# A change to a kernel

A Trainium2 kernel in Tile. Each change is traced through the code before it is run; then its result is given, and at the end why.

## The inputs

From the reference program:

~~~python
D_MODEL = 2048
BATCH = 1
SEQ = 256
DEPTH = 1
MEM_LEN = 256
EPS = 1e-6
MLSTM_HEADS = 4
MLSTM_QK = 128
MLSTM_V = 256
MLSTM_CHUNK = 64
CONV_WIDTH = 4
HGRN_HEADS = 8
HGRN_DK = 128
HGRN_DV = 128
HGRN_CHUNK = 16
XATTN_HEADS = 4
XATTN_HEAD_DIM = D_MODEL // XATTN_HEADS
D_FF = 5632
MLSTM_QK_W = MLSTM_HEADS * MLSTM_QK
MLSTM_V_W = MLSTM_HEADS * MLSTM_V
HGRN_K_W = HGRN_HEADS * HGRN_DK
HGRN_V_W = HGRN_HEADS * HGRN_DV
SPLIT_SIZES = (MLSTM_QK_W, MLSTM_QK_W, MLSTM_V_W, MLSTM_V_W, MLSTM_HEADS, MLSTM_HEADS,
               HGRN_K_W, HGRN_K_W, HGRN_V_W, HGRN_V_W, D_MODEL, D_MODEL)
D_IN = (2 * MLSTM_QK_W + 2 * MLSTM_V_W + 2 * MLSTM_HEADS + 2 * HGRN_K_W + 2 * HGRN_V_W + 2 * D_MODEL)
kernel_name = 'hybrid_mlstm_hgrn2_macaron_block'
~~~

The reference program's inputs, by name, type and shape:

~~~text
x: float32 [1, 256, 2048]
mem: float32 [1, 256, 2048]
norm_ffn1: float32 [1, 2048]
ffn1_w1: float32 [1, 2048, 5632]
ffn1_w3: float32 [1, 2048, 5632]
ffn1_w2: float32 [1, 5632, 2048]
norm_mix: float32 [1, 2048]
w_in: float32 [1, 2048, 11272]
mlstm_conv_w: float32 [1, 4, 1024]
mlstm_conv_b: float32 [1, 1024]
mlstm_ig_bias: float32 [1, 4]
mlstm_fg_bias: float32 [1, 4]
mlstm_head_norm: float32 [1, 1024]
hgrn_lb_logits: float32 [2, 1024]
hgrn_head_norm: float32 [1, 1024]
w_proj_m: float32 [1, 1024, 2048]
w_proj_h: float32 [1, 1024, 2048]
w_out: float32 [1, 2048, 2048]
norm_xattn: float32 [1, 2048]
norm_mem: float32 [1, 2048]
xattn_wq: float32 [1, 2048, 2048]
xattn_wkv: float32 [1, 2048, 4096]
xattn_wo: float32 [1, 2048, 2048]
norm_ffn2: float32 [1, 2048]
ffn2_w1: float32 [1, 2048, 5632]
ffn2_w3: float32 [1, 2048, 5632]
ffn2_w2: float32 [1, 5632, 2048]
norm_final: float32 [2048]
~~~

## The kernel

This version passes the check below.

~~~python
from collections import deque
from contextlib import ExitStack
import numpy as np
import concourse.bacc as bacc
import concourse.bass as bass
import concourse.tile as tile
from concourse import mybir
from concourse._compat import with_exitstack
from concourse.bass_utils import run_bass_kernel_spmd
F32 = mybir.dt.float32
F32R = mybir.dt.float32r
AF = mybir.ActivationFunctionType
ALU = mybir.AluOpType
AX = mybir.AxisListType
PSUM = bass.MemoryType.PSUM
P = 128
T = 256
D = 2048
DFF = 5632
EPS = 1e-6
NEG = -1.0e30
LEVELS = (1, 2, 4, 8, 16, 32, 64)
QK_SCALE = 128 ** -0.5
C_ID, C_ONE, C_LE, C_GT, C_M0, C_M1, C_LV = 0, 128, 256, 384, 512, 641, 898
C_END = C_LV + 64 * len(LEVELS)
ROWS = [
    ("norm_ffn1", 16), ("norm_mix", 16), ("norm_xattn", 16), ("norm_mem", 16), ("norm_ffn2", 16),
    ("mlstm_head_norm", 8), ("hgrn_head_norm", 8), ("hgrn_lb_logits", 16),
    ("mlstm_conv_b", 8),
    ("mlstm_conv_w", 32),
]
def constants():
    c = np.zeros((P, C_END), np.float32)
    r = np.arange(P)[:, None]
    s = np.arange(P)[None, :]
    c[:, C_ID:C_ID + P] = r == s
    c[:, C_ONE:C_ONE + P] = 1.0
    c[:, C_LE:C_LE + P] = r <= s
    c[:, C_GT:C_GT + P] = r > s
    c[:, C_M0:C_M0 + P] = np.where(s > r, NEG, 0.0)
    c[:, C_M1 + 129:C_M1 + 257] = np.where(s > r, NEG, 0.0)
    for i, l in enumerate(LEVELS):
        same = (r // (2 * l)) == (s // (2 * l))
        right = np.flatnonzero((s[0] // l) % 2 == 1)
        c[:, C_LV + i * 64:C_LV + (i + 1) * 64] = (same & ((r // l) % 2 == 0))[:, right]
    return c
class Sub:
    def __init__(self, unit, index, mm):
        self.unit, self.index, self.mm = unit, index, mm
        self.hi = self.lo = None
class Unit:
    def __init__(self, wap, row0, nk, n0, n, nsub):
        self.wap, self.row0, self.nk, self.n0, self.n, self.nsub = wap, row0, nk, n0, n, nsub
        self.raw = None
class Block:
    SPLIT_AHEAD = 3
    LOAD_AHEAD = 9
    def __init__(self, ctx, tc, a, out):
        self.tc, self.nc, self.a, self.out = tc, tc.nc, a, out
        pool = lambda name, bufs, **kw: ctx.enter_context(tc.tile_pool(name=name, bufs=bufs, **kw))
        self.const = pool("const", 1)
        self.xp = pool("xp", 1)
        self.wraw = pool("wraw", 5)
        self.whi = pool("whi", 4)
        self.wlo = pool("wlo", 4)
        self.s4 = pool("s4", 22)
        self.s2 = pool("s2", 4)
        self.small = pool("small", 4)
        self.acc = pool("acc", 4, space=PSUM)
        self.tr = pool("tr", 4, space=PSUM)
        self.steps = []
        self.now = 0
        self.timed = []
        self.bg = deque()
        self.uid = 0
    def nm(self, s):
        self.uid += 1
        return f"{s}_{self.uid}"
    def t4(self, shape, dtype=F32, name="t"):
        return self.s4.tile(shape, dtype, name=self.nm(name), tag="s4")
    def t2(self, shape, dtype=F32, name="t"):
        return self.s2.tile(shape, dtype, name=self.nm(name), tag="s2")
    def sm(self, n, name="sm", tag=None, bufs=None):
        kw = {} if bufs is None else {"bufs": bufs}
        return self.small.tile([P, n], F32, name=self.nm(name), tag=tag or f"sm{n}", **kw)
    def ps(self, shape, name="ps"):
        return self.tr.tile(shape, F32, name=self.nm(name), tag="tr")
    def pacc(self, shape, name="pa"):
        return self.acc.tile(shape, F32, name=self.nm(name), tag="acc")
    def do(self, fn):
        self.steps.append(fn)
    def after(self, ticks, fn):
        self.timed.append((self.now + ticks, fn))
    def tick(self):
        self.now += 1
        due = [f for t, f in self.timed if t <= self.now]
        self.timed = [(t, f) for t, f in self.timed if t > self.now]
        for f in due:
            f()
        if self.bg:
            self.bg.popleft()()
    def flush(self, bg=True):
        while self.timed:
            due, self.timed = self.timed, []
            for _, f in sorted(due, key=lambda x: x[0]):
                f()
        while bg and self.bg:
            self.bg.popleft()()
    def load(self, u, parts=1):
        if u.raw is None:
            u.raw = self.wraw.tile([P, u.nk, u.n], F32, name=self.nm("wr"), tag="wr")
            src = u.wap[u.row0:u.row0 + u.nk * P, u.n0:u.n0 + u.n].rearrange("(k p) n -> p k n", p=P)
            step = u.nk // parts
            for k in range(0, u.nk, step):
                self.nc.sync.dma_start(u.raw[:, k:k + step, :], src[:, k:k + step, :])
    def split(self, s):
        if s.hi is not None:
            return
        u = s.unit
        self.load(u)
        nk = u.nk // u.nsub
        raw = u.raw[:, s.index * nk:(s.index + 1) * nk, :]
        s.hi = self.whi.tile([P, nk, u.n], F32R, name=self.nm("wh"), tag="wh")
        s.lo = self.wlo.tile([P, nk, u.n], F32R, name=self.nm("wl"), tag="wl")
        self.nc.scalar.copy(s.hi, raw)
        self.nc.vector.tensor_sub(s.lo, raw, s.hi.bitcast(F32))
    def run(self):
        subs = [s for s in self.steps if isinstance(s, Sub)]
        i = 0
        for st in self.steps:
            if not isinstance(st, Sub):
                st()
                continue
            for s in subs[i:i + self.LOAD_AHEAD + 1]:
                self.load(s.unit)
            for s in subs[i:i + self.SPLIT_AHEAD + 1]:
                self.split(s)
            st.mm(st.hi, st.lo)
            self.tick()
            i += 1
        self.flush()
    def gemm_nat(self, ops, wap, n0, n, evac, kts=None, row0=0, late=0):
        nc = self.nc
        box = {}
        pairs = ops
        nkt = 4 * len(pairs) if kts is None else kts
        def mm_for(k0, nk):
            def mm(hi, lo, ts=(0, 1)):
                if k0 == 0:
                    box["ps"] = [self.pacc([P, n]) for _ in range(2)]
                if k0 >= nkt - 2 * late and len(ts) == 2:
                    ts = (0,)
                    box.setdefault("late", []).append(lambda: mm(hi, lo, (1,)))
                for j in range(nk):
                    kt = k0 + j
                    xh, xl = pairs[kt // 4]
                    for t in ts:
                        sl = slice(t * P, (t + 1) * P)
                        a_h, a_l = xh[:, kt % 4, sl], xl[:, kt % 4, sl]
                        o = box["ps"][t]
                        nc.tensor.matmul(o, a_h, hi[:, j, :], start=(kt == 0), stop=False)
                        nc.tensor.matmul(o, a_h, lo[:, j, :], start=False, stop=False)
                        nc.tensor.matmul(o, a_l, hi[:, j, :], start=False, stop=(kt == nkt - 1))
            return mm
        for k0 in range(0, nkt, 4):
            u = Unit(wap, row0 + k0 * P, 4, n0, n, 2)
            for q in range(2):
                self.steps.append(Sub(u, q, mm_for(k0 + 2 * q, 2)))
        if not late:
            self.do(lambda: evac(box["ps"]))
            return
        def finish():
            evac(box["ps"], (0,))
            for f in box["late"]:
                f()
            evac(box["ps"], (1,))
        self.do(finish)
    def gemm_tr(self, ops, wap, n0, evac):
        nc = self.nc
        box = {}
        nkt = 4 * len(ops)
        def mm_for(k0, nk):
            def mm(hi, lo):
                if k0 == 0:
                    box["ps"] = [self.pacc([P, T]) for _ in range(2)]
                for j in range(nk):
                    kt = k0 + j
                    xh, xl = ops[kt // 4][0][:, kt % 4, :], ops[kt // 4][1][:, kt % 4, :]
                    for c in range(2):
                        sl = slice(c * P, (c + 1) * P)
                        o = box["ps"][c]
                        nc.tensor.matmul(o, hi[:, j, sl], xh, start=(kt == 0), stop=False)
                        nc.tensor.matmul(o, hi[:, j, sl], xl, start=False, stop=False)
                        nc.tensor.matmul(o, lo[:, j, sl], xh, start=False, stop=(kt == nkt - 1))
            return mm
        for k0 in range(0, nkt, 8):
            u = Unit(wap, k0 * P, 8, n0, 256, 2)
            for q in range(2):
                self.steps.append(Sub(u, q, mm_for(k0 + 4 * q, 4)))
        self.do(lambda: evac(box["ps"]))
    def turn(self, src, gain, dst, halves=(0, 1)):
        nc = self.nc
        hi, lo = dst
        for h in halves:
            ps = self.ps([P, 2, T])
            for j in range(2):
                for t in range(2):
                    c = (2 * h + j) * P
                    nc.tensor.transpose(ps[:, j, t * P:(t + 1) * P], src(t)[:, c:c + P], self.ident)
            if gain is None:
                nc.scalar.copy(hi[:, 2 * h:2 * h + 2, :], ps)
                nc.vector.tensor_sub(lo[:, 2 * h:2 * h + 2, :], ps, hi[:, 2 * h:2 * h + 2, :].bitcast(F32))
            else:
                for j in range(2):
                    k = 2 * h + j
                    g = gain[:, k:k + 1]
                    nc.scalar.activation(hi[:, k, :], ps[:, j, :], AF.Copy, scale=g)
                    nc.vector.scalar_tensor_tensor(
                        lo[:, k, :], in0=ps[:, j, :], scalar=g, in1=hi[:, k, :].bitcast(F32),
                        op0=ALU.mult, op1=ALU.subtract)
    def pair(self):
        return (self.t4([P, 4, T], F32R, "oh"), self.t4([P, 4, T], F32R, "ol"))
    def turn_later(self, src, gain, dst, ticks=1):
        self.after(ticks, lambda: self.turn(src, gain, dst, (0,)))
        self.after(ticks + 1, lambda: self.turn(src, gain, dst, (1,)))
    def turn_on_vector(self, src, gain, dst, ticks=1):
        nc = self.nc
        box = {}
        sv = src.rearrange("p t (k j c) -> p t k j c", k=4, j=4)
        def blocks(i):
            if i == 0:
                box["t"] = self.t4([P, 4, T], name="tt")
            dv = box["t"].rearrange("p k (t i c) -> p t k i c", t=2, i=4)
            for j in range(4):
                nc.vector.transpose(dv[32 * j:32 * j + 32, :, :, i, :], sv[32 * i:32 * i + 32, :, :, j, :])
        def parts():
            hi, lo = dst
            tt = box["t"]
            if gain is None:
                nc.scalar.copy(hi, tt)
                nc.vector.tensor_sub(lo, tt, hi.bitcast(F32))
                return
            for k in range(4):
                g = gain[:, k:k + 1]
                nc.scalar.activation(hi[:, k, :], tt[:, k, :], AF.Copy, scale=g)
                nc.vector.scalar_tensor_tensor(lo[:, k, :], in0=tt[:, k, :], scalar=g, in1=hi[:, k, :].bitcast(F32),
                                               op0=ALU.mult, op1=ALU.subtract)
        for i in range(4):
            self.after(ticks + i, lambda i=i: blocks(i))
        self.after(ticks + 4, parts)
    def setup(self):
        nc, a = self.nc, self.a
        c = self.const.tile([P, C_END], F32, name="cst")
        sl = lambda o, n=P: c[:, o:o + n]
        self.ident, self.ones = sl(C_ID), sl(C_ONE)
        self.le, self.gt = sl(C_LE), sl(C_GT)
        self.m0, self.m1 = sl(C_M0, 129), sl(C_M1, 257)
        self.lv, at = [], C_LV
        for l in LEVELS:
            self.lv.append(sl(at, 64))
            at += 64
        self.mhalf = self.const.tile([P, 8], F32, name="mhalf")
        cols = self.const.tile([P, sum(n for _, n in ROWS)], F32, name="cols")
        self.col, groups, at = {}, [], 0
        for name, n in ROWS:
            if len(groups) < 2 or at + n - groups[-1][0][1] > P:
                groups.append([])
            groups[-1].append((name, at, n))
            self.col[name] = cols[:, at:at + n]
            at += n
        self.stages = []
        def load(group):
            st = self.const.tile([P, P], F32, name=self.nm("stage"))
            first = group[0][1]
            for name, o, n in group:
                src = a[name]
                dims = " ".join("abc"[:len(src.shape)])
                src = src.rearrange(f"{dims} -> ({dims})")
                nc.scalar.dma_start(st[o - first:o - first + n, :], src.rearrange("(k p) -> k p", p=P))
            end = group[-1][1] + group[-1][2]
            def turn():
                ps = self.ps([P, P])
                n = end - first
                nc.tensor.transpose(ps[:, :n], st[:n, :], self.ident[:n, :n])
                nc.vector.tensor_copy(cols[:, first:end], ps[:, :n])
            return turn
        nc.scalar.dma_start(self.ident, a["consts"][:, :P])
        turn_first = load(groups[0])
        nc.vector.memset(self.mhalf, -0.5)
        def rest():
            nc.scalar.dma_start(c[:, P:], a["consts"][:, P:])
            turns = [load(g) for g in groups[1:]]
            self.gbias = self.const.tile([P, 8], F32, name="gbias")
            nc.scalar.dma_start(self.gbias[:, 0:4], a["mlstm_ig_bias"][0].partition_broadcast(P))
            nc.scalar.dma_start(self.gbias[:, 4:8], a["mlstm_fg_bias"][0].partition_broadcast(P))
            def finish():
                for t in turns:
                    t()
                self.lower_bounds()
            self.after(4, finish)
        self.after(12, rest)
        return turn_first
    def lower_bounds(self):
        nc = self.nc
        l0, l1 = self.col["hgrn_lb_logits"][:, 0:8], self.col["hgrn_lb_logits"][:, 8:16]
        w = self.const.tile([P, 5, 8], F32, name="lbw")
        self.lb = self.const.tile([P, 8], F32, name="lb")
        self.oml = self.const.tile([P, 8], F32, name="oml")
        nc.vector.tensor_max(w[:, 0], l0, l1)
        nc.vector.tensor_sub(w[:, 1], l0, w[:, 0])
        nc.vector.tensor_sub(w[:, 2], l1, w[:, 0])
        nc.scalar.activation(w[:, 1:3], w[:, 1:3], AF.Exp)
        nc.vector.tensor_add(w[:, 3], w[:, 1], w[:, 2])
        nc.vector.reciprocal(w[:, 3], w[:, 3])
        nc.vector.tensor_mul(w[:, 1], w[:, 1], w[:, 3])
        nc.vector.tensor_mul(w[:, 2], w[:, 2], w[:, 3])
        nc.vector.tensor_add(w[:, 4], w[:, 1], w[:, 2])
        nc.vector.tensor_sub(self.lb, w[:, 4], w[:, 1])
        nc.vector.tensor_scalar(self.oml, self.lb, -1.0, 1.0, op0=ALU.mult, op1=ALU.add)
    def load_x(self):
        nc = self.nc
        self.x = [self.xp.tile([P, 2, 512], F32, name=f"x{c}") for c in range(4)]
        units = []
        for st in self.steps:
            if isinstance(st, Sub) and st.unit not in units:
                units.append(st.unit)
            if len(units) == 3:
                break
        for c in range(4):
            src = self.a["x"][0][:, c * 512:(c + 1) * 512].rearrange("(t p) n -> p t n", p=P)
            if c == 0:
                for t in range(2):
                    nc.sync.dma_start(self.x[c][:, t, :], src[:, t, :])
            else:
                nc.sync.dma_start(self.x[c], src)
            if c < 3:
                self.load(units[c], parts=2 if c == 0 else 1)
    def rstd_of(self, ss, n, dim):
        nc = self.nc
        ms = self.sm(n, "ms")
        nc.vector.tensor_scalar(ms, ss, 1.0 / dim, EPS, op0=ALU.mult, op1=ALU.add)
        r = self.sm(n, "rstd", tag=f"rstd{n}")
        nc.gpsimd.tensor_tensor(r, ms, self.mhalf[:, :n], op=ALU.pow)
        return r
    def squares(self, src, ss_col):
        junk = self.t2([P, 512], name="junk")
        self.nc.scalar.activation(junk[:, :src.shape[-1]], src, AF.Square, accum_out=ss_col)
    class Norm:
        pass
    def norm_begin(self, gain):
        n = self.Norm()
        n.ss = self.small.tile([P, 2, 4], F32, name=self.nm("ss"), tag="ss")
        n.gain = None if gain is None else self.col[gain]
        n.ops = [None] * 4
        n.count = 0
        return n
    def norm_chunk(self, n, c, ticks=1):
        if n.gain is not None:
            n.ops[c] = self.pair()
            g = n.gain[:, 4 * c:4 * c + 4]
            if c < 3:
                self.turn_on_vector(self.x[c], g, n.ops[c], ticks)
            else:
                self.turn_later(lambda t: self.x[c][:, t, :], g, n.ops[c], ticks)
        self.squares_of(n, c)
    def squares_of(self, n, c):
        for t in range(2):
            self.squares(self.x[c][:, t, :], n.ss[:, t, c:c + 1])
        n.count += 1
        if n.count == 4:
            s = self.sm(2, "sst")
            self.nc.vector.tensor_reduce(s, n.ss, axis=AX.X, op=ALU.add)
            n.rstd = self.rstd_of(s, 2, D)
    def add_to_x(self, c, ps, scale, norm, ts=(0, 1)):
        nc = self.nc
        for t in ts:
            xs = self.x[c][:, t, :]
            if scale == 1.0:
                nc.vector.tensor_add(xs, ps[t], xs)
            else:
                nc.vector.scalar_tensor_tensor(xs, in0=ps[t], scalar=scale, in1=xs, op0=ALU.mult, op1=ALU.add)
        if norm is not None:
            norm()
    def ffn(self, norm, w1, w3, w2, chunk_done, end=False):
        nc = self.nc
        ops = LazyOps(lambda: norm().ops)
        for f0, f1 in ((0, 6), (6, 11)):
            us = [None] * (f1 - f0)
            for f in range(f0, f1):
                box = {}
                def evac_a(ps, box=box):
                    box["s"] = self.t4([P, 2, 512], name="sil")
                    for t in range(2):
                        nc.scalar.activation(box["s"][:, t, :], ps[t], AF.Silu, scale=norm().rstd[:, t:t + 1])
                def evac_b(ps, box=box, f=f, us=us, f0=f0):
                    s = box["s"]
                    for t in range(2):
                        nc.vector.scalar_tensor_tensor(
                            s[:, t, :], in0=ps[t], scalar=norm().rstd[:, t:t + 1], in1=s[:, t, :],
                            op0=ALU.mult, op1=ALU.mult)
                    us[f - f0] = self.pair()
                    self.turn_on_vector(s, None, us[f - f0])
                self.gemm_nat(ops, w1, f * 512, 512, evac_a)
                self.gemm_nat(ops, w3, f * 512, 512, evac_b)
            for c in range(4):
                last = f1 == 11
                def evac(ps, ts=(0, 1), c=c, last=last):
                    done = (lambda: chunk_done(c, ts)) if end else (lambda: chunk_done(c))
                    self.add_to_x(c, ps, 0.5, done if last else None, ts)
                self.gemm_nat(LazyOps(lambda us=us: us, f1 - f0), w2, c * 512, 512, evac, row0=f0 * 512,
                              late=4 if end and last and c == 3 else 0)
    def row_scale(self, n):
        nc = self.nc
        d = self.t2([P, 2, P], name="dg")
        ps = self.ps([P, T])
        for t in range(2):
            nc.vector.tensor_scalar(d[:, t, :], self.ident, n.rstd[:, t:t + 1], None, op0=ALU.mult)
            nc.tensor.matmul(ps[:, t * P:(t + 1) * P], self.ones, d[:, t, :], start=True, stop=True)
        self.R = self.const.tile([P, T], F32, name="rowscale")
        nc.vector.tensor_copy(self.R, ps)
    def mixer(self, norm, chunk_done):
        nc, a = self.nc, self.a
        w = a["w_in"][0]
        ops = LazyOps(lambda: norm().ops)
        H = [dict(), dict()]
        M = {}
        self.Y = {"h": [None] * 2, "m": [None] * 2}
        def start():
            self.row_scale(norm())
        first = [True]
        def scaled(dst, ps):
            if first[0]:
                start()
                first[0] = False
            nc.vector.tensor_mul(dst, ps, self.R)
        for g in range(4):
            b, hh = g // 2, 2 * (g % 2)
            def evac_f(ps, b=b, hh=hh):
                if hh == 0:
                    H[b]["f"] = self.t4([P, 4, T], name="f")
                for c in range(2):
                    scaled(H[b]["f"][:, hh + c, :], ps[c])
            def evac_q(ps, b=b, hh=hh):
                if hh == 0:
                    H[b]["q"] = self.t4([P, 4, T], name="q")
                for c in range(2):
                    scaled(H[b]["q"][:, hh + c, :], ps[c])
                if hh == 2:
                    self.hgrn_levels(H[b], b)
            self.gemm_tr(ops, w, 4104 + g * 256, evac_f)
            self.gemm_tr(ops, w, 3080 + g * 256, evac_q)
        def nat_evac(box, key, j, func=None, n=512):
            def evac(ps):
                r = norm().rstd
                box[key][j] = self.t4([P, 2, n], name=key)
                for t in range(2):
                    nc.scalar.activation(box[key][j][:, t, :], ps[t], func or AF.Copy, scale=r[:, t:t + 1])
            return evac
        HB = {"v": [None] * 2, "g": [None] * 2}
        for j in range(2):
            self.gemm_nat(ops, w, 5128 + 512 * j, 512, nat_evac(HB, "v", j))
        for j in range(2):
            self.gemm_nat(ops, w, 6152 + 512 * j, 512, nat_evac(HB, "g", j, AF.Silu))
        self.do(lambda: [self.bg.extend(self.hgrn_out(H[b], HB, b)) for b in range(2)])
        MO = [None] * 2
        def evac_o(j):
            def evac(ps):
                r = norm().rstd
                if j == 0:
                    for i in range(2):
                        MO[i] = self.t4([P, 2, 512], name="mo")
                lo = 344 * j
                hi = min(lo + 344, 1024)
                for i in range(2):
                    s, e = max(lo, 512 * i), min(hi, 512 * (i + 1))
                    if s < e:
                        for t in range(2):
                            nc.scalar.activation(MO[i][:, t, s - 512 * i:e - 512 * i], ps[t][:, s - lo:e - lo],
                                                 AF.Sigmoid, scale=r[:, t:t + 1])
                if j == 2:
                    gs = self.small.tile([P, 2, 8], F32, name=self.nm("gs"), tag="gs")
                    for t in range(2):
                        nc.vector.scalar_tensor_tensor(
                            gs[:, t, :], in0=ps[t][:, 336:344], scalar=r[:, t:t + 1], in1=self.gbias,
                            op0=ALU.mult, op1=ALU.add)
                    M["gates"] = gs
                    self.bg.extend(self.mlstm_weights(M))
            return evac
        for j in range(3):
            self.gemm_nat(ops, w, 2048 + 344 * j, 344, evac_o(j))
        for key, base in (("q", 0), ("k", 512)):
            for g in range(2):
                def evac_c(ps, key=key, g=g, base=base):
                    if g == 0:
                        M[key] = self.t4([P, 4, T], name="m" + key)
                    for c in range(2):
                        raw = self.t2([P, 3 + T], name="cv")
                        nc.vector.memset(raw[:, 0:3], 0.0)
                        scaled(raw[:, 3:], ps[c])
                        h = 2 * g + c
                        ch = base // P + h
                        self.bg.append(lambda raw=raw, h=h, ch=ch: self.conv(raw, M[key][:, h, :], ch))
                self.gemm_tr(ops, w, base + g * 256, evac_c)
        self.do(lambda: self.bg.extend(self.mlstm_scores(M)))
        MV = {"v": [None] * 2}
        for j in range(2):
            self.gemm_nat(ops, w, 1024 + 512 * j, 512, nat_evac(MV, "v", j))
        self.do(lambda: self.bg.extend(self.mlstm_out(M, MV, MO)))
        merged = [None] * 4
        G = {}
        for c in range(4):
            for key, base in (("gm", 7176), ("gh", 9224)):
                def evac_g(ps, key=key):
                    r = norm().rstd
                    G[key] = self.t4([P, 2, 512], name=key)
                    for t in range(2):
                        nc.scalar.activation(G[key][:, t, :], ps[t], AF.Sigmoid, scale=r[:, t:t + 1])
                self.gemm_nat(ops, w, base + 512 * c, 512, evac_g)
            if c == 0:
                self.do(lambda: self.flush())
            def evac_m(ps):
                for t in range(2):
                    nc.vector.tensor_mul(G["gm"][:, t, :], ps[t], G["gm"][:, t, :])
            def evac_h(ps, c=c):
                gm, gh = G["gm"], G["gh"]
                for t in range(2):
                    nc.vector.tensor_mul(gh[:, t, :], ps[t], gh[:, t, :])
                    nc.vector.tensor_add(gm[:, t, :], gm[:, t, :], gh[:, t, :])
                merged[c] = self.pair()
                if c < 3:
                    self.turn_on_vector(gm, None, merged[c])
                else:
                    self.turn_later(lambda t: gm[:, t, :], None, merged[c])
            self.gemm_nat(LazyOps(lambda: self.Y["m"], 2), a["w_proj_m"][0], 512 * c, 512, evac_m)
            self.gemm_nat(LazyOps(lambda: self.Y["h"], 2), a["w_proj_h"][0], 512 * c, 512, evac_h)
        for c in range(4):
            def evac(ps, c=c):
                self.add_to_x(c, ps, 1.0, lambda: chunk_done(c))
            self.gemm_nat(LazyOps(lambda: merged, 4), a["w_out"][0], 512 * c, 512, evac)
    def hgrn_levels(self, h, b):
        nc = self.nc
        S = {}
        flat = lambda t: t.rearrange("p h t -> p (h t)")
        def compact(l):
            S["qt", l] = self.t2([P, 512], name="qt")
            return S["qt", l]
        def prep_f():
            f = h["f"]
            nc.scalar.activation(f, f, AF.Sigmoid)
            for i in range(4):
                hd = 4 * b + i
                nc.vector.tensor_scalar(f[:, i, :], f[:, i, :], self.oml[:, hd:hd + 1], self.lb[:, hd:hd + 1],
                                        op0=ALU.mult, op1=ALU.add)
        def prep_k():
            S["k"] = self.t4([P, 4, T], name="k")
            nc.vector.tensor_scalar(S["k"], h["f"], 1.0, -QK_SCALE, op0=ALU.subtract, op1=ALU.mult)
            nc.scalar.activation(h["q"], h["q"], AF.Silu)
            qt = compact(1)
            nc.vector.tensor_mul(qt.rearrange("p (n l) -> p n l", l=1), halves(h["q"], 1)[1], halves(h["f"], 1)[1])
        def prep_g():
            nc.vector.tensor_scalar_max(h["f"], h["f"], 2.0 ** -60)
            S["pre"] = self.t4([P, 4, T], name="pre")
            nc.scalar.activation(S["pre"], h["f"], AF.Ln)
            S["suf"] = self.t4([P, 4, T], name="suf")
            nc.gpsimd.memset(S["suf"], 0.0)
            S["kt"] = self.t4([P, 4, T], name="kt")
            nc.vector.tensor_copy(S["kt"], S["k"])
            S["at"] = self.t4([P, 2, 4, P], name="at")
            h["at"] = S["at"]
        def halves(t, l):
            v = flat(t).rearrange("p (n two l) -> p n two l", two=2, l=l)
            return v[:, :, 0, :], v[:, :, 1, :]
        def diag():
            for j in range(2):
                ps = self.ps([P, 4, P])
                sl = slice(j * P, (j + 1) * P)
                for i in range(4):
                    nc.tensor.matmul(ps[:, i, :], S["k"][:, i, sl], h["q"][:, i, sl], start=True, stop=True)
                nc.vector.tensor_mul(S["at"][:, j], ps, self.ident.unsqueeze(1).broadcast_to([P, 4, P]))
        def pick(i):
            l = LEVELS[i]
            kt, qt = S["k"] if l == 1 else S["kt"], S["qt", l]
            ps = self.ps([P, 2, 4, 64])
            for j in range(2):
                for g in range(4):
                    nc.tensor.matmul(ps[:, j, g, :], kt[:, g, j * P:(j + 1) * P],
                                     qt[:, g * P + j * 64:g * P + j * 64 + 64], start=True, stop=True)
            msk = self.lv[i].bitcast(mybir.dt.int32).rearrange("p (n l) -> p n l", l=l)
            n = 64 // l
            for j in range(2):
                dst = S["at"][:, j].rearrange("p g (n two l) -> p g n two l", two=2, l=l)[:, :, :, 1, :]
                nc.vector.copy_predicated(dst, msk.unsqueeze(1).broadcast_to([P, 4, n, l]),
                                          ps[:, j].rearrange("p g (n l) -> p g n l", l=l))
        def merge(l):
            pl, pr = halves(S["pre"], l)
            sl, _ = halves(S["suf"], l)
            n = 1024 // (2 * l)
            nc.vector.tensor_add(sl, sl, pr[:, :, l - 1:l].broadcast_to([P, n, l]))
            nc.vector.tensor_add(pr, pr, pl[:, :, l - 1:l].broadcast_to([P, n, l]))
        def decay(l):
            _, pr = halves(S["pre"], l)
            sl, _ = halves(S["suf"], l)
            _, qr = halves(h["q"], l)
            kl, _ = halves(S["k"], l)
            qo = compact(l).rearrange("p (n l) -> p n l", l=l)
            ko, _ = halves(S["kt"], l)
            n = 1024 // (2 * l)
            ek = self.t2([P, n, l], name="ek")
            nc.scalar.activation(qo, pr, AF.Exp)
            nc.scalar.activation(ek, sl, AF.Exp)
            nc.vector.tensor_mul(qo, qo, qr)
            nc.vector.tensor_mul(ko, kl, ek)
        def cross():
            ps = self.ps([P, 4, P])
            for i in range(4):
                nc.tensor.matmul(ps[:, i, :], S["kt"][:, i, 0:P], S["qt", 128][:, i * P:(i + 1) * P], start=True, stop=True)
            h["ax"] = self.small.tile([P, 4, P], F32, name=self.nm("ax"), tag="ax", bufs=2)
            nc.scalar.copy(h["ax"], ps)
        ths = [prep_f, prep_k, prep_g, diag, lambda: pick(0)]
        for i, l in enumerate(LEVELS):
            ths.append(lambda l=l: merge(l))
            ths.append(lambda l=l: decay(2 * l))
            ths.append((lambda i=i: pick(i + 1)) if i + 1 < len(LEVELS) else cross)
        self.bg.extend(ths)
    def hgrn_out(self, h, hb, b):
        nc = self.nc
        def one(t):
            ps = self.ps([P, 4, P])
            for i in range(4):
                v = [hb["v"][b][:, s, i * P:(i + 1) * P] for s in range(2)]
                if t == 0:
                    nc.tensor.matmul(ps[:, i, :], h["at"][:, 0, i, :], v[0], start=True, stop=True)
                else:
                    nc.tensor.matmul(ps[:, i, :], h["ax"][:, i, :], v[0], start=True, stop=False)
                    nc.tensor.matmul(ps[:, i, :], h["at"][:, 1, i, :], v[1], start=False, stop=True)
            sq = self.t2([P, 4, P], name="hsq")
            nc.scalar.activation(sq, ps, AF.Square)
            ss = self.sm(4, "hss")
            nc.vector.tensor_reduce(ss, sq, axis=AX.X, op=ALU.add)
            r = self.rstd_of(ss, 4, 128)
            y = hb["g"][b]
            for i in range(4):
                ys = y[:, t, i * P:(i + 1) * P]
                nc.vector.scalar_tensor_tensor(ys, in0=ps[:, i, :], scalar=r[:, i:i + 1], in1=ys,
                                               op0=ALU.mult, op1=ALU.mult)
        def turn(half):
            if half == 0:
                self.Y["h"][b] = self.pair()
            y = hb["g"][b]
            self.turn(lambda t: y[:, t, :], self.col["hgrn_head_norm"][:, 4 * b:4 * b + 4], self.Y["h"][b], (half,))
        return [lambda: one(0), lambda: one(1), lambda: turn(0), lambda: turn(1)]
    def conv(self, raw, dst, ch):
        nc = self.nc
        cw = self.col["mlstm_conv_w"]
        nc.vector.tensor_scalar(dst, raw[:, 0:T], cw[:, ch:ch + 1], None, op0=ALU.mult)
        for j in range(1, 4):
            nc.vector.scalar_tensor_tensor(dst, in0=raw[:, j:j + T], scalar=cw[:, 8 * j + ch:8 * j + ch + 1],
                                           in1=dst, op0=ALU.mult, op1=ALU.add)
        nc.scalar.activation(dst, dst, AF.Silu, bias=self.col["mlstm_conv_b"][:, ch:ch + 1])
    def mlstm_weights(self, m):
        nc = self.nc
        gs = m["gates"]
        m["mt"] = self.small.tile([P, 4, 2], F32, name="mt", tag="mt", bufs=1)
        m["nmt"] = self.small.tile([P, 4, 2], F32, name="nmt", tag="nmt", bufs=1)
        m["e"] = [None] * 4
        def logs():
            f = gs[:, :, 4:8]
            ab = self.small.tile([P, 2, 4], F32, name="fab", tag="fab", bufs=1)
            lf = self.small.tile([P, 2, 4], F32, name="lf", tag="lf", bufs=1)
            nc.vector.scalar_tensor_tensor(ab, in0=f, scalar=-1.0, in1=f, op0=ALU.mult, op1=ALU.max)
            nc.scalar.activation(ab, ab, AF.Exp, scale=-1.0)
            nc.scalar.activation(ab, ab, AF.Ln, bias=1.0)
            nc.vector.scalar_tensor_tensor(lf, in0=f, scalar=0.0, in1=ab, op0=ALU.min, op1=ALU.subtract)
            m["lf"] = lf
        def head(h):
            lf = [m["lf"][:, t, h:h + 1] for t in range(2)]
            ig = [gs[:, t, h:h + 1] for t in range(2)]
            di = self.small.tile([P, P], F32, name=self.nm("di"), tag="di", bufs=1)
            r0 = self.small.tile([P, 129], F32, name=self.nm("r0"), tag="r0", bufs=1)
            r1 = self.small.tile([P, 257], F32, name=self.nm("r1"), tag="r1", bufs=1)
            for t, r, o in ((0, r0, 0), (1, r1, 129)):
                nc.vector.tensor_scalar(di, self.ident, ig[t], None, op0=ALU.mult)
                nc.vector.scalar_tensor_tensor(r[:, o:o + P], in0=self.gt, scalar=lf[t], in1=di,
                                               op0=ALU.mult, op1=ALU.add)
            nc.vector.tensor_copy(r0[:, 128:129], lf[0])
            nc.vector.tensor_copy(r1[:, 0:129], lf[1].broadcast_to([P, 129]))
            p0 = self.ps([P, 129])
            p1 = self.ps([P, 257])
            nc.tensor.matmul(p0, self.le, r0, start=True, stop=True)
            nc.tensor.matmul(p1[:, 0:129], self.ones, r0, start=True, stop=False)
            nc.tensor.matmul(p1[:, 0:129], self.le, r1[:, 0:129], start=False, stop=True)
            nc.tensor.matmul(p1[:, 129:257], self.le, r1[:, 129:257], start=True, stop=True)
            e = self.small.tile([P, 129 + 257], F32, name=self.nm("ew"), tag="ew", bufs=4)
            m["e"][h] = e
            for t, p, msk, o, n in ((0, p0, self.m0, 0, 129), (1, p1, self.m1, 129, 257)):
                nc.vector.tensor_tensor_reduce(e[:, o:o + n], p, msk, 1.0, -3.0e38, ALU.add, ALU.max,
                                               accum_out=m["mt"][:, h, t:t + 1])
            nc.vector.tensor_scalar(m["nmt"][:, h, :], m["mt"][:, h, :], -1.0, None, op0=ALU.mult)
            for t, o, n in ((0, 0, 129), (1, 129, 257)):
                nc.scalar.activation(e[:, o:o + n], e[:, o:o + n], AF.Exp, bias=m["nmt"][:, h, t:t + 1])
        return [logs] + [lambda h=h: head(h) for h in range(4)]
    def mlstm_scores(self, m):
        nc = self.nc
        m["den"] = self.small.tile([P, 4, 2], F32, name="den", tag="den", bufs=1)
        m["st"] = [None] * 4
        def head(h):
            e = m["e"][h]
            q, k = m["q"][:, h, :], m["k"][:, h, :]
            p = self.ps([P, 384])
            nc.tensor.matmul(p[:, 0:128], q[:, 0:P], k[:, 0:P], start=True, stop=True)
            nc.tensor.matmul(p[:, 128:384], q[:, P:T], k, start=True, stop=True)
            s = self.t2([P, 384], name="ms")
            nc.vector.tensor_tensor_reduce(s[:, 0:128], p[:, 0:128], e[:, 0:128], QK_SCALE, 0.0, ALU.mult, ALU.add,
                                           accum_out=m["den"][:, h, 0:1])
            d2 = self.sm(2, "d2")
            for i, o in ((0, 129), (1, 258)):
                nc.vector.tensor_tensor_reduce(
                    s[:, 128 + 128 * i:256 + 128 * i], p[:, 128 + 128 * i:256 + 128 * i], e[:, o:o + 128],
                    QK_SCALE, 0.0, ALU.mult, ALU.add, accum_out=d2[:, i:i + 1])
            nc.vector.tensor_add(m["den"][:, h, 1:2], d2[:, 0:1], d2[:, 1:2])
            m["s"] = s
        def turn(h):
            s = m["s"]
            p = self.ps([P, 384])
            for i in range(3):
                nc.tensor.transpose(p[:, i * P:(i + 1) * P], s[:, i * P:(i + 1) * P], self.ident)
            st = m["e"][h][:, 0:384]
            nc.scalar.copy(st, p)
            m["st"][h] = st
        def den():
            d = m["den"]
            en = self.small.tile([P, 4, 2], F32, name="en", tag="en", bufs=1)
            nc.scalar.activation(en, m["nmt"], AF.Exp)
            nc.vector.scalar_tensor_tensor(d, in0=d, scalar=-1.0, in1=d, op0=ALU.mult, op1=ALU.max)
            nc.vector.tensor_max(d, d, en)
            nc.vector.reciprocal(d, d)
        ths = []
        for h in range(4):
            ths += [lambda h=h: head(h), lambda h=h: turn(h)]
        return ths + [den]
    def mlstm_out(self, m, mv, mo):
        nc = self.nc
        def head(h):
            st = m["st"][h]
            v = [mv["v"][h // 2][:, s, (h % 2) * 256:(h % 2) * 256 + 256] for s in range(2)]
            p = self.ps([P, 2, 256])
            nc.tensor.matmul(p[:, 0, :], st[:, 0:P], v[0], start=True, stop=True)
            nc.tensor.matmul(p[:, 1, :], st[:, P:2 * P], v[0], start=True, stop=False)
            nc.tensor.matmul(p[:, 1, :], st[:, 2 * P:3 * P], v[1], start=False, stop=True)
            ss = self.sm(2, "mss")
            for t in range(2):
                self.squares(p[:, t, :], ss[:, t:t + 1])
            rd = m["den"][:, h, :]
            nc.vector.tensor_mul(ss, ss, rd)
            nc.vector.tensor_mul(ss, ss, rd)
            r = self.rstd_of(ss, 2, 256)
            rr = self.sm(2, "mrr")
            nc.vector.tensor_mul(rr, r, rd)
            y = mo[h // 2]
            for t in range(2):
                ys = y[:, t, (h % 2) * 256:(h % 2) * 256 + 256]
                nc.vector.scalar_tensor_tensor(ys, in0=p[:, t, :], scalar=rr[:, t:t + 1], in1=ys,
                                               op0=ALU.mult, op1=ALU.mult)
        def turn(b, half):
            if half == 0:
                self.Y["m"][b] = self.pair()
            y = mo[b]
            self.turn(lambda t: y[:, t, :], self.col["mlstm_head_norm"][:, 4 * b:4 * b + 4], self.Y["m"][b], (half,))
        ths = []
        for b in range(2):
            ths += [lambda b=b: head(2 * b), lambda b=b: head(2 * b + 1)]
            ths += [lambda b=b: turn(b, 0), lambda b=b: turn(b, 1)]
        return ths
    def mem_prep(self):
        nc = self.nc
        mem, self.memT = [None] * 4, [None] * 4
        ss = self.small.tile([P, 2, 4], F32, name="memss", tag="memss", bufs=1)
        box = {}
        def ld(c):
            mem[c] = self.t4([P, 2, 512], name="mem")
            nc.sync.dma_start(mem[c], self.a["mem"][0][:, c * 512:(c + 1) * 512].rearrange("(t p) n -> p t n", p=P))
        def sq(c):
            for t in range(2):
                self.squares(mem[c][:, t, :], ss[:, t, c:c + 1])
            if c == 3:
                s = self.sm(2, "mst")
                nc.vector.tensor_reduce(s, ss, axis=AX.X, op=ALU.add)
                box["r"] = self.rstd_of(s, 2, D)
        def sc(c):
            for t in range(2):
                nc.vector.tensor_scalar(mem[c][:, t, :], mem[c][:, t, :], box["r"][:, t:t + 1], None, op0=ALU.mult)
            self.memT[c] = self.pair()
        def tn(c, half):
            self.turn(lambda t: mem[c][:, t, :], self.col["norm_mem"][:, 4 * c:4 * c + 4], self.memT[c], (half,))
        ths = [lambda c=c: ld(c) for c in range(4)] + [lambda c=c: sq(c) for c in range(4)]
        for c in range(4):
            ths += [lambda c=c: sc(c), lambda c=c: tn(c, 0), lambda c=c: tn(c, 1)]
        return ths
    def cross_attention(self, norm, chunk_done):
        nc, a = self.nc, self.a
        mops = LazyOps(lambda: self.memT)
        ops = LazyOps(lambda: norm().ops)
        wkv, wq, wo = a["xattn_wkv"][0], a["xattn_wq"][0], a["xattn_wo"][0]
        K, V, Q, O = [None] * 4, [None] * 4, [None] * 4, [None] * 4
        scale = 512 ** -0.5
        def to(dst, h, g):
            def evac(ps):
                if g == 0:
                    dst[h] = self.t4([P, 4, T], name="kq")
                for c in range(2):
                    nc.scalar.copy(dst[h][:, 2 * g + c, :], ps[c])
            return evac
        def to_q(h, g):
            def evac(ps):
                if g == 0:
                    Q[h] = self.pair()
                hi, lo = Q[h]
                for c in range(2):
                    k = 2 * g + c
                    nc.scalar.copy(hi[:, k, :], ps[c])
                    nc.vector.tensor_sub(lo[:, k, :], ps[c], hi[:, k, :].bitcast(F32))
            return evac
        def parts(src, n, box, key):
            hi, lo = self.t4([P, n, 1024 // n], F32R, "ph"), self.t4([P, n, 1024 // n], F32R, "pl")
            nc.scalar.copy(hi, src)
            nc.vector.tensor_sub(lo, src, hi.bitcast(F32))
            box[key] = (hi, lo)
        def three(o, l, r, first, last):
            nc.tensor.matmul(o, l[0], r[0], start=first, stop=False)
            nc.tensor.matmul(o, l[0], r[1], start=False, stop=False)
            nc.tensor.matmul(o, l[1], r[0], start=False, stop=last)
        for h in range(4):
            for g in range(2):
                self.gemm_tr(mops, wkv, 512 * h + 256 * g, to(K, h, g))
        for h in range(4):
            def evac_v(ps, h=h):
                V[h] = self.t4([P, 2, 512], name="v")
                for t in range(2):
                    nc.scalar.copy(V[h][:, t, :], ps[t])
            self.gemm_nat(mops, wkv, 2048 + 512 * h, 512, evac_v)
        S = {}
        def scores(h):
            r = norm().rstd
            rs = self.sm(2, "rs")
            nc.vector.tensor_scalar(rs, r, scale, None, op0=ALU.mult)
            p = self.ps([P, 2, T])
            pr = self.t2([P, 2, T], name="pr")
            mx, sm = self.sm(2, "mx"), self.sm(2, "sum")
            for t in range(2):
                for j in range(4):
                    three(p[:, t, :], [x[:, j, t * P:(t + 1) * P] for x in Q[h]], [x[:, j, :] for x in S["k"]],
                          j == 0, j == 3)
            nc.vector.tensor_reduce(mx, p, axis=AX.X, op=ALU.max)
            nc.vector.scalar_tensor_tensor(mx, in0=mx, scalar=-1.0, in1=rs, op0=ALU.mult, op1=ALU.mult)
            for t in range(2):
                nc.scalar.activation(pr[:, t, :], p[:, t, :], AF.Exp, scale=rs[:, t:t + 1], bias=mx[:, t:t + 1],
                                     accum_out=sm[:, t:t + 1])
            nc.vector.reciprocal(sm, sm)
            for t in range(2):
                nc.vector.tensor_scalar(pr[:, t, :], pr[:, t, :], sm[:, t:t + 1], None, op0=ALU.mult)
            S["pr"] = pr
        def turn(h):
            pr = S["pr"]
            p = self.ps([P, 2, T])
            for mt in range(2):
                for t in range(2):
                    nc.tensor.transpose(p[:, mt, t * P:(t + 1) * P], pr[:, t, mt * P:(mt + 1) * P], self.ident)
            hi = self.s2.tile([P, 2, T], F32R, name=self.nm("pth"), tag="s2")
            lo = self.s2.tile([P, 2, T], F32R, name=self.nm("ptl"), tag="s2")
            nc.scalar.copy(hi, p)
            nc.vector.tensor_sub(lo, p, hi.bitcast(F32))
            S["pt"] = (hi, lo)
        def out(h, half):
            pt = S["pt"]
            if half == 0:
                O[h] = self.pair()
            hi, lo = O[h]
            p = self.ps([P, 2, T])
            for j in range(2):
                d = 2 * half + j
                for mt in range(2):
                    three(p[:, j, :], [x[:, mt, d * P:(d + 1) * P] for x in S["v"]], [x[:, mt, :] for x in pt],
                          mt == 0, mt == 1)
            sl = slice(2 * half, 2 * half + 2)
            nc.scalar.copy(hi[:, sl, :], p)
            nc.vector.tensor_sub(lo[:, sl, :], p, hi[:, sl, :].bitcast(F32))
        for h in range(4):
            for g in range(2):
                self.gemm_tr(ops, wq, 512 * h + 256 * g, to_q(h, g))
                if g == 0:
                    self.do(lambda h=h: self.bg.extend([lambda: parts(K[h], 4, S, "k")]))
            self.do(lambda h=h: self.bg.extend([
                lambda: parts(V[h], 2, S, "v"), lambda: scores(h), lambda: None, lambda: turn(h),
                lambda: out(h, 0), lambda: out(h, 1)]))
        for c in range(4):
            def evac(ps, c=c):
                self.add_to_x(c, ps, 1.0, lambda: chunk_done(c))
            self.gemm_nat(LazyOps(lambda: O, 4), wo, 512 * c, 512, evac)
    def build(self):
        nc, a = self.nc, self.a
        N = {}
        def begin(name):
            if name not in N:
                N[name] = self.norm_begin(name if name != "final" else None)
            return N[name]
        gf = []
        def first(turn_gains):
            self.load_x()
            n = begin("norm_ffn1")
            n.ops = [self.pair() for _ in range(4)]
            src = lambda c: (lambda t: self.x[c][:, t, :])
            turn_gains()
            for i in range(8):
                c, h = i // 2, i % 2
                fn = lambda c=c, h=h: self.turn(src(c), n.gain[:, 4 * c:4 * c + 4], n.ops[c], (h,))
                if i < 2:
                    fn()
                else:
                    self.after(i - 1, fn)
            for c in range(4):
                self.after(4 + c, lambda c=c: self.squares_of(n, c))
        def done(name):
            return lambda c: self.norm_chunk(begin(name), c)
        def done_last(c, ts):
            fin = begin("final")
            for t in ts:
                xs = self.x[c][:, t, :]
                self.squares(xs, fin.ss[:, t, c:c + 1])
                if c < 3:
                    nc.vector.tensor_mul(xs, xs, gf[c])
                    continue
                s = self.sm(1, "sst")
                nc.vector.tensor_reduce(s, fin.ss[:, t, :], axis=AX.X, op=ALU.add)
                r = self.rstd_of(s, 1, D)
                nc.vector.tensor_mul(xs, xs, gf[c])
                for c2 in range(4):
                    xs = self.x[c2][:, t, :]
                    if c2 % 2:
                        nc.scalar.activation(xs, xs, AF.Copy, scale=r)
                    else:
                        nc.vector.tensor_scalar(xs, xs, r, None, op0=ALU.mult)
                    nc.sync.dma_start(self.out[0][t * P:(t + 1) * P, c2 * 512:(c2 + 1) * 512], xs)
        turn_gains = self.setup()
        self.ffn(lambda: N["norm_ffn1"], a["ffn1_w1"][0], a["ffn1_w3"][0], a["ffn1_w2"][0], done("norm_mix"))
        self.mixer(lambda: N["norm_mix"], done("norm_xattn"))
        self.insert_mem()
        self.cross_attention(lambda: N["norm_xattn"], done("norm_ffn2"))
        def gains():
            for c in range(2):
                g = self.t4([P, 1024], name="gf")
                nc.scalar.dma_start(g, a["norm_final"][c * 1024:(c + 1) * 1024].partition_broadcast(P))
                gf.extend([g[:, 0:512], g[:, 512:1024]])
        self.ffn(lambda: N["norm_ffn2"], a["ffn2_w1"][0], a["ffn2_w3"][0], a["ffn2_w2"][0], done_last, end=True)
        n = len(self.steps)
        self.steps.insert(n - 60, gains)
        first(turn_gains)
        self.run()
    def insert_mem(self):
        subs = [i for i, s in enumerate(self.steps) if isinstance(s, Sub)]
        self.steps.insert(subs[-28], lambda: self.bg.extend(self.mem_prep()))
class LazyOps:
    def __init__(self, get, n=4):
        self.get, self.n = get, n
    def __len__(self):
        return self.n
    def __getitem__(self, i):
        return self.get()[i]
@with_exitstack
def hybrid_block(ctx: ExitStack, tc: tile.TileContext, args, out):
    Block(ctx, tc, args, out).build()
_INS = ['x', 'mem', 'norm_ffn1', 'ffn1_w1', 'ffn1_w3', 'ffn1_w2', 'norm_mix', 'w_in', 'mlstm_conv_w', 'mlstm_conv_b',
        'mlstm_ig_bias', 'mlstm_fg_bias', 'mlstm_head_norm', 'hgrn_lb_logits', 'hgrn_head_norm', 'w_proj_m',
        'w_proj_h', 'w_out', 'norm_xattn', 'norm_mem', 'xattn_wq', 'xattn_wkv', 'xattn_wo', 'norm_ffn2', 'ffn2_w1',
        'ffn2_w3', 'ffn2_w2', 'norm_final']
def kernel(**inputs):
    nc = bacc.Bacc("TRN2", target_bir_lowering=False, num_devices=1)
    arrays, args = {}, {}
    for name in _INS + ["consts"]:
        a = constants() if name == "consts" else np.ascontiguousarray(inputs[name])
        arrays[f"in_{name}"] = a
        args[name] = nc.dram_tensor(f"in_{name}", a.shape, mybir.dt.from_np(a.dtype), kind="ExternalInput").ap()
    out = nc.dram_tensor("out_0", (1, T, D), F32, kind="ExternalOutput").ap()
    with tile.TileContext(nc) as tc:
        hybrid_block(tc, args, out)
    r = run_bass_kernel_spmd(nc, [arrays], core_ids=[0])
    return r.results[0]["out_0"]
~~~

## The check

Each version is built for the chip and then run in the instruction-level simulator with its race detector on. The run must end, and the outputs must be finite and agree with the reference within bounds. A version can fail by a data race, a semaphore race, a deadlock, NaN or inf, wrong values, a read of memory that it has not written, or a refusal by the build. The simulator fills memory that was never written with NaN and refuses most reads of bytes that still belong to an earlier tile. Tile gives a tile its slot at its first write; tiles of one tag take their slots in the order in which the code first writes them, while other ready work may be reordered; a deadlock over slots is found when the kernel is built.

## Change 1, to the kernel above

~~~diff
--- before.py
+++ after.py
@@ -53,7 +53,7 @@
         self.wap, self.row0, self.nk, self.n0, self.n, self.nsub = wap, row0, nk, n0, n, nsub
         self.raw = None
 class Block:
-    SPLIT_AHEAD = 3
+    SPLIT_AHEAD = 4
     LOAD_AHEAD = 9
     def __init__(self, ctx, tc, a, out):
         self.tc, self.nc, self.a, self.out = tc, tc.nc, a, out
@@ -61,9 +61,9 @@
         self.const = pool("const", 1)
         self.xp = pool("xp", 1)
         self.wraw = pool("wraw", 5)
-        self.whi = pool("whi", 4)
-        self.wlo = pool("wlo", 4)
-        self.s4 = pool("s4", 22)
+        self.whi = pool("whi", 5)
+        self.wlo = pool("wlo", 5)
+        self.s4 = pool("s4", 20)
         self.s2 = pool("s2", 4)
         self.small = pool("small", 4)
         self.acc = pool("acc", 4, space=PSUM)
~~~

### Trace

1. The diff, by hunk.
 - `SPLIT_AHEAD` 3 → 4: `run` splits the current Sub and four more.
 - `whi` and `wlo` 4 → 5 slots (tags "wh", "wl").
 - `s4` 22 → 20 slots: tag "s4", shared by every `t4` and `pair` tile.

2. Space. A split tile is at most 2·512·4 or 4·256·4 = 4096 bytes, and an s4 tile is at most 4·256·4 = 4096. The change is +1·4096 +1·4096 −2·4096 = 0 bytes per partition, so the total is unchanged.

3. Do the deeper splits exceed their slots? At Sub 0, `subs[0:5]` writes five hi and five lo tiles, filling five slots. At Sub 1 only Sub 5 is new; it takes Sub 0's slot after that Sub's matmuls. A middle trip i adds i+4 and reuses i−1. At the end the slice shortens. Does the `late` path hold splits longer? `late=4` defers the t=1 half for k0 ≥ 16−8 in the final w2 gemm (nkt is 20, so k0 ≥ 12): four Subs of two k-tiles. Their hi/lo live until `finish`. Four held tiles fit five slots, and no later Sub wants one.

4. Raw weights. Units hold two Subs; a raw tile is freed after its second split, which now comes one Sub earlier. `LOAD_AHEAD` 9 requests later units, whose DMAs wait on those splits. No split needs a later load, so nothing closes a loop here.

5. s4 in the early mixer. `ops` holds 4 pairs = 8 tiles until the last gate gemm. During HGRN block 1, around tick 64: 8 ops, at0, four v/g tiles, and q, k, pre, suf, kt, at = 6, giving 19. It fits 20. Around tick 123: ops 8, Y["h"] 4, MO 2, MV 2, first Y["m"] pair 2 = 18. Also fits.

6. s4 after `self.flush()` at c=0. Held: ops 8 (gates of c=1..3 read them) and Y 8 (projections up to c=3 read them) = 16. gm and gh make 18. In `evac_h`, gh dies after the add and `turn_on_vector` writes "tt": 16+gm+tt = 18. `parts` writes merged[0]: 16+tt+2 = 19. It settles at 18.

7. c=1. gm and gh: 18+2 = 20, exactly full. gh dies after its add; tt takes its slot: 18+gm+tt = 20. gm dies after the block transposes. Then `parts`: `nc.scalar.copy(hi, tt)` takes the 20th slot (18+tt+hi). `nc.vector.tensor_sub(lo, tt, hi.bitcast(F32))` needs a 21st, while it reads both tt and hi itself.

8. Could some holder be released without that lo? merged[0] is read only by w_out, later. Y is read by proj_m and proj_h at c=2 and 3. ops is read by the gates of c=3. Can PE run ahead to them? `acc` has 4 slots: c=2 gates gm and gh take two each and may finish. proj_m at c=2 then needs acc slots, so it needs `evac_g` for gm, whose first write to its new s4 tile queues behind lo for a slot. The c=3 gates take acc tiles after proj_m. So ops and Y cannot be released: lo → slot → c=3 gates → acc → evac_g c=2 → s4 slot → behind lo.

9. Does the same count contradict the 22-slot version? There lo[1] is the 21st and fits; c=2 gm, gh reach 22; tt with gm is 22. At `parts` of c=2, 20+tt+hi = 22 and lo waits, but the c=3 gates gm and gh fit in the four acc slots and complete without evacuation, releasing the eight ops tiles. The wait ends. With 20 slots the block comes one chunk earlier, where two projections stand between the gates and the last read of ops. The counts agree with both.

10. Remaining hazards. No operand, dtype, access pattern or PSUM use changed, so legality and bank use stay as they were; slot reuse is ordered by releases.

11. Weighing. The split pools are sound and space is equal. The s4 cycle at merged[1] depends on lifetimes and the order of first writes, not on timing; reordering ready work does not free a tile. The forecast is a slot deadlock, found when the kernel is built.

Verdict before the run: it deadlocks (chance of passing: 4 in 100).

### Result

The version deadlocked.

~~~text
DeadlockException: Deadlock detected!
Tile ol_334_2061 (needed by I-2166, InstTensorTensor from kernel.py::241) is waiting for a slot of tag 's4' of pool 's4' (bufs=20); all of that tag's slots are held by oh_10_113, oh_12_115, oh_141_852, oh_189_1154, oh_237_1456, oh_285_1758, oh_333_2060, oh_6_109, oh_8_111, oh_93_550, ol_11_114, ol_13_116, ol_142_853, ol_190_1155, ol_238_1457, ol_286_1759, ol_7_110, ol_94_551, ol_9_112, tt_339_2080.
Tile wh_393_2445 (needed by I-2447, InstTensorCopy from kernel.py::125) is waiting for a slot of tag 'wh' of pool 'whi' (bufs=5); all of that tag's slots are held by wh_353_2185, wh_356_2203, wh_385_2393, wh_388_2411, wh_390_2427.
Tile pa_402_2501 (needed by I-2503, InstMatmult from kernel.py::161) is waiting for a slot of tag 'acc' of pool 'acc' (bufs=4); all of that tag's slots are held by pa_337_2066, pa_338_2067, pa_370_2293, pa_371_2294.
Tile wr_404_2515 (needed by I-2516, InstDMACopy from kernel.py::115) is waiting for a slot of tag 'wr' of pool 'wraw' (bufs=5); all of that tag's slots are held by wr_377_2341, wr_382_2375, wr_387_2409, wr_392_2443, wr_397_2477.
If the tiles on a line above must be live at the same time, raise bufs= for their tag or give some of them another tag.
  line 983, in kernel: with tile.TileContext(nc) as tc:
~~~

## Trying a fix

Steps 7 and 8 found this: `ol_334_2061` is the `lo` of `merged[1]`, refused by `bufs=20` while `oh_333_2060` and `tt_339_2080` stay held. `pool("s4", 20)` set it off; 22 slots are needed, so their 8192 bytes must come from one `wraw` slot.

~~~diff
--- before.py
+++ after.py
@@ -55,5 +55,5 @@
 class Block:
     SPLIT_AHEAD = 4
-    LOAD_AHEAD = 9
+    LOAD_AHEAD = 7
     def __init__(self, ctx, tc, a, out):
         self.tc, self.nc, self.a, self.out = tc, tc.nc, a, out
@@ -61,8 +61,8 @@
         self.const = pool("const", 1)
         self.xp = pool("xp", 1)
-        self.wraw = pool("wraw", 5)
+        self.wraw = pool("wraw", 4)
         self.whi = pool("whi", 5)
         self.wlo = pool("wlo", 5)
-        self.s4 = pool("s4", 20)
+        self.s4 = pool("s4", 22)
         self.s2 = pool("s2", 4)
         self.small = pool("small", 4)
~~~

With 22 slots, `merged[1]` fits; at `merged[2]` the c=3 gates can finish and release `ops`. Two s4 tiles cost 8192 bytes, exactly one raw tile, so space is unchanged. `LOAD_AHEAD` 7 spans four units, or five from an odd Sub, whose first unit is already split. The five-deep splits stay. The remaining risk is an unforeseen queue order among raw loads, mem loads and splits, which seems small. Chance of passing: 91 in 100.

The patched version passed the check.

The pass confirms 22 s4 slots and 4 raw slots with the five-deep splits; it was not run on a chip, nor any hunk alone. "`lo` of `merged[1]`" is false: it is that of `us[5]` in ffn1. "Steps 7 and 8 found this" is thus false too. "22 slots are needed": that stop needs 21. "Must come from one `wraw` slot": nothing shows that it must. The patch cures the fault and gives up raw prefetch depth.

## Why change 1 failed

The first half of the FFN overfills tag "s4"; ids `oh_6` to `ol_13` place it in ffn1. The eight tiles of `n.ops = [self.pair() for _ in range(4)]` stay live for the second half `(6, 11)`. The half `(0, 6)` keeps a pair per f in `us` until the w2 gemms read them: at f=5, 8 + 5·2 = 18.

`tt_339_2080` is the 19th once its "sil" source is released, and `oh_333_2060` the 20th. `nc.vector.tensor_sub(lo, tt, hi.bitcast(F32))` needs `ol_334_2061`, a 21st, while it is itself the last reader of tt.

No `us` tile can leave: every w2 gemm reads all six pairs, and us[5] is incomplete. The other lines are likely downstream of it.

The rule, from the message and the stated check, is that tiles live together need that many slots. Before the change, 22 slots covered the 21, and `pool("s4", 22)` does so again.

On a chip. The build stops while the instructions are being ordered, so no program exists and nothing reaches a chip.

The trace in hindsight. The outcome was right, by a wrong place: the trace blamed merged[1] in the mixer, while the build stopped in ffn1.

Step 5 opened with "s4 in the early mixer", so the FFN was never counted. Step 7 found the right mechanism, the `parts` subtraction that needs lo while holding tt and hi, but no run shows it at merged[1]. The try took over that place from steps 7 and 8 without checking the ids.

Step 11 is false in "the s4 cycle at merged[1]": the reported one is at us[5]. Step 9 is false in "the block comes one chunk earlier": it comes in ffn1. Step 3 is loose in "k0 ≥ 16−8": with nkt 20 it is 20−8 = 12, as its own bracket says.

Step 5's tick positions were not derived. The pass of the patched version settles that 22 slots suffice, not steps 8 and 9's account of why.

To carry over. When a shared tag loses slots, count the live tiles at every phase from the first, including the last trip of the loop that accumulates results, and count an instruction's inputs together with the output it must still be given.
